# A change to a kernel

A Trainium2 kernel in Tile for eight cores. Each change is traced through the code before it is run; then its result is given, and at the end why.

## The inputs

From the reference program:

~~~python
D_MODEL = 1024
BATCH = 1
SEQ = 256
DEPTH = 2
N_Q_HEADS = 16
N_KV_HEADS = 2
HEAD_DIM = 64
WINDOW = 128
ATT_BLOCK = 128
GLA_HEADS = 4
GLA_DK = 128
GLA_DV = 256
GLA_RANK = 16
GLA_GATE_NORMALIZER = 16.0
GLA_CHUNK = 16
D_FF = 2816
N_MOD = 9
EPS = 1e-6
ATT_Q_W = N_Q_HEADS * HEAD_DIM
ATT_KV_W = N_KV_HEADS * HEAD_DIM
GLA_K_W = GLA_HEADS * GLA_DK
GLA_V_W = GLA_HEADS * GLA_DV
IN_SPLIT_SIZES = (ATT_Q_W, ATT_KV_W, ATT_KV_W, GLA_K_W, GLA_K_W, GLA_V_W, GLA_RANK, GLA_V_W, D_MODEL, D_MODEL)
IN_COLS = ATT_Q_W + 2 * ATT_KV_W + 2 * GLA_K_W + 2 * GLA_V_W + GLA_RANK + 2 * D_MODEL
kernel_name = 'hybrid_swa_gla_macaron_adaln'
_drawn_inputs = setup_float32
def setup_float32(seed: int = 0) -> dict:
    key = jax.random.key(0)
    ks = jax.random.split(key, 20)
    def w(k, shape, fan_in, gain=1.0):
        return jax.random.normal(k, shape, jnp.float32) * (gain * fan_in ** -0.5)
    def norm_gain(k, shape):
        return 1.0 + 0.02 * jax.random.normal(k, shape, jnp.float32)
    L = DEPTH
    return {
        'x': jax.random.normal(ks[0], (BATCH, SEQ, D_MODEL), jnp.float32),
        'c': jax.random.normal(ks[1], (BATCH, D_MODEL), jnp.float32),
        'ada_w': w(ks[2], (L, D_MODEL, N_MOD * D_MODEL), D_MODEL, 0.5),
        'ada_b': 0.02 * jax.random.normal(ks[3], (L, N_MOD * D_MODEL), jnp.float32),
        'norm1': norm_gain(ks[4], (L, D_MODEL)),
        'ffn1_w_in': w(ks[5], (L, D_MODEL, 2 * D_FF), D_MODEL),
        'ffn1_w_out': w(ks[6], (L, D_FF, D_MODEL), D_FF),
        'norm_mix': norm_gain(ks[7], (L, D_MODEL)),
        'mix_w_in': w(ks[8], (L, D_MODEL, IN_COLS), D_MODEL),
        'attn_sinks': jax.random.normal(ks[9], (L, N_Q_HEADS), jnp.float32),
        'gla_w_gate': w(ks[10], (L, GLA_RANK, GLA_K_W), GLA_RANK),
        'gla_b_gate': 0.1 * jax.random.normal(ks[11], (L, GLA_K_W), jnp.float32),
        'gla_out_norm': norm_gain(ks[12], (L, GLA_DV)),
        'mix_w_out': w(ks[13], (L, D_MODEL, D_MODEL), D_MODEL),
        'norm2': norm_gain(ks[14], (L, D_MODEL)),
        'ffn2_w_in': w(ks[15], (L, D_MODEL, 2 * D_FF), D_MODEL),
        'ffn2_w_out': w(ks[16], (L, D_FF, D_MODEL), D_FF),
        'final_norm': norm_gain(ks[17], (D_MODEL,)),
    }
def setup_float32(seed=0):
    import zlib
    import numpy as np
    out = dict(_drawn_inputs(seed))
    spreads = {}
    factors = {'norm1': 8.0,
     'norm_mix': 8.0,
     'attn_sinks': 64.0,
     'gla_b_gate': 7.801,
     'gla_out_norm': 8.0,
     'norm2': 8.0,
     'final_norm': 8.115}
    for name, (base, spread) in spreads.items():
        noise = np.random.default_rng([zlib.crc32(name.encode()), seed]).standard_normal(out[name].shape)
        drawn = base * np.exp(spread * noise) if base else spread * noise
        out[name] = __import__('jax').numpy.asarray(drawn.astype(out[name].dtype))
    for name, factor in factors.items():
        out[name] = (out[name] * factor).astype(out[name].dtype)
    return out
def setup_inputs():
    return {k: jnp.asarray(v).astype(jnp.bfloat16) for k, v in setup_float32(0).items()}
~~~

## The kernel

This version passes the check below. Parts that the changes do not touch are left out, as marked.

~~~python
import numpy as np
import concourse.bass as bass
from concourse import mybir
ALL = ("core_a", "core_b", "hbm")
G8 = [list(range(8))]
F32 = mybir.dt.float32
F16 = mybir.dt.float16
BF = mybir.dt.bfloat16
I32 = mybir.dt.int32
ACT = mybir.ActivationFunctionType
ALU = mybir.AluOpType
AX = mybir.AxisListType
EPS = 1e-6
D = 1024
FS = 352
W = 144
US = 16.0
def input_shard_spec():
    pair = ("core_a", "core_b")
    return {
        "x": (None, None, ALL),
        "norm1": (None, ALL),
        "norm_mix": (None, ALL),
        "norm2": (None, ALL),
        "final_norm": (ALL,),
        "ffn1_w_out": (None, ALL, None),
        "ffn2_w_out": (None, ALL, None),
        "attn_sinks": (None, ALL),
        "gla_w_gate": (None, None, pair),
        "gla_b_gate": (None, pair),
        "gla_out_norm": (None, "hbm"),
    }
def kernel(tc, ins, outs):
    nc = tc.nc
    from contextlib import ExitStack
    with ExitStack() as es:
        cst = es.enter_context(tc.sbuf_pool(name="cst", bufs=1))
        wpool = es.enter_context(tc.sbuf_pool(name="wts", bufs=1))
        rbuf = es.enter_context(tc.sbuf_pool(name="rbuf", bufs=1))
        wk = es.enter_context(tc.sbuf_pool(name="wk", bufs=2))
        xp = es.enter_context(tc.sbuf_pool(name="xp", bufs=1))
        pp = es.enter_context(tc.psum_pool(name="pp", bufs=1))
        v, a, pe, g, sp = nc.vector, nc.scalar, nc.tensor, nc.gpsimd, nc.sync
        shared = []
        def rb(shape, dt, name):
            t = rbuf.tile(shape, dt, name=name)
            shared.append(t[:])
            return t
        R = {}
# ... lines 50 to 52 left out
        def ssbuf(key, quad0):
            if quad0:
                t, q = sst[nslot[0]], 0
                nslot[0] += 1
            else:
                t, q = sst[nslot[1] // 3], 1 + nslot[1] % 3
                nslot[1] += 1
            R[key] = t[32 * q:32 * q + 8, :]
            P0[key] = 32 * q
# ... lines 62 to 77 left out
        sem_of = {k: cc.sems[i] for i, k in enumerate(R)}
        def gather(key, src, out=None, pat="R p f -> S p R f", a2a=False):
            out = (R[key] if key[0] in ("ss", "sg") else R[key][:]) if out is None else out
            kw = {"rearrange" if a2a else "repeat": pat}
            inc = cc.remote_dma_broadcast_einops(out, src, remote_sem=sem_of[key], **kw)
            cc.wait_inc(sem_of[key], inc, acquire=[out])
        EV = {}
        now = [0.0]
        pe_free = [0.0]
        banks = [pp.tile([128, 512], F32, name=f"bank{i}") for i in range(8)]
        free = list(banks)
        class St:
            def __init__(self, gen, clock, parent=None):
                self.gen, self.clock, self.parent = gen, clock, parent
                self.kids, self.block, self.send = 0, None, None
        streams = []
        def spawn(gen, clock=0.0, parent=None):
            streams.append(St(gen, clock, parent))
        def ready(st):
            if st.kids:
                return None
            if st.block is None:
                return st.clock
            kind, arg = st.block
            if kind == "until":
                t = EV.get(arg)
                return None if t is None else max(st.clock, t)
            return st.clock if len(free) >= arg else None
        def run():
            while streams:
                best = None
                for st in streams:
                    t = ready(st)
                    if t is not None and (best is None or t < best[0]):
                        best = (t, st)
                assert best is not None, [(s.block, s.clock) for s in streams]
                t, st = best
                st.clock = t
                val = None
                if st.block is not None and st.block[0] == "bank":
                    val = [free.pop(0) for _ in range(st.block[1])]
                st.block = None
                now[0] = t
                try:
                    y = st.gen.send(val)
                except StopIteration:
                    streams.remove(st)
                    if st.parent is not None:
                        st.parent.kids -= 1
                        st.parent.clock = max(st.parent.clock, st.clock)
                    continue
                if isinstance(y, list):
                    st.kids = len(y)
                    for gq in y:
                        spawn(gq, st.clock, st)
                elif isinstance(y, tuple) and y[0] == "pe":
                    pe_free[0] = max(st.clock, pe_free[0]) + y[1]
                    st.clock = pe_free[0]
                elif isinstance(y, tuple):
                    st.block = y
                else:
                    st.clock += y
        def done(key, d=0.0):
            EV[key] = now[0] + d
        pid_s = sp.partition_id()
        pid_a = a.partition_id()
        pid_v = v.partition_id()
        paced = []
        WINDOW = 3
        def load(out, in_):
            i = sp.dma_start(out=out, in_=in_)
            if len(paced) >= WINDOW:
                tc.add_manual_dep(
                    i.ins,
                    paced[-WINDOW].ins.name,
                    mybir.DependencyInfo(mybir.DependencyClass.Sync, mybir.DependencyReason.DATA),
                    reason="pace",
                )
            paced.append(i)
        vrow1 = cst.tile([12, 128], BF, name="vrow1")
        xrow = cst.tile([128, 2, 128], BF, name="xrow")
        a.dma_start(out=xrow[:], in_=ins["x"][0].rearrange("(t p) f -> p t f", p=128))
        a.dma_start(out=vrow1[0:8, :], in_=ins["c"][0].rearrange("(k p) -> k p", p=128))
        a.dma_start(out=vrow1[8:10, :], in_=ins["norm1"][:, :])
        a.dma_start(out=vrow1[10:12, :], in_=ins["ada_b"][0].rearrange("(j n) -> j n", n=1024)[0:2, bass.ds(pid_a * 128, 128)])
        ada01_t = wpool.tile([128, 2304], BF, name="ada", bufs=4)
        ada01 = ada01_t[:, 0:2048].rearrange("p (k j n) -> p k j n", k=8, j=2)
        for j in (1, 0):
            for kk in (0, 4):
                load(ada01[:, kk:kk + 4, j, :], ins["ada_w"][0].rearrange("(k p) n -> p k n", p=128)[:, kk:kk + 4, bass.ds(pid_s * 128 + j * 1024, 128)])
        vrow2 = cst.tile([32, 128], BF, name="vrow2")
        row = [0]
        def vec(src, n):
            r0 = row[0]
            a.dma_start(out=vrow2[r0:r0 + n, :], in_=src)
            row[0] += n
            return r0
        v_n = {1: vec(ins["norm_mix"][:, :], 2), 2: vec(ins["norm2"][:, :], 2)}
        v_fn = vec(ins["final_norm"][:].unsqueeze(0), 1)
        v_gn = vec(ins["gla_out_norm"][:, :], 2)
        v_bg = vec(ins["gla_b_gate"][:, :], 2)
        v_ab = {
            0: vec(ins["ada_b"][0, bass.ds(pid_a * 896 + 2048, 896)].rearrange("(j n) -> j n", n=128), 7),
            1: vec(ins["ada_b"][1, bass.ds(pid_a * 1152, 1152)].rearrange("(j n) -> j n", n=128), 9),
        }
        NV = row[0]
        sinkb = cst.tile([128, 2, 2], BF, name="sinkb")
        a.dma_start(out=sinkb[:], in_=ins["attn_sinks"][:, :].partition_broadcast(128))
        wg = cst.tile([128, 2, 128], BF, name="wg")
        a.dma_start(out=wg[64:80], in_=ins["gla_w_gate"][:, :, :].rearrange("l r n -> r l n"))
        ptab = np.zeros((8, 8, 1), np.float32)
        for r in range(8):
            for q in range(8):
                ptab[r, q, :] = 1.0 if r // 2 == q // 2 else 0.0
        ptab_d = nc.inline_tensor(ptab, name="pairtab")
        pairm = cst.tile([8, 1], F32, name="pairm")
        a.dma_start(out=pairm[:], in_=ptab_d[bass.ds(pid_a, 1)].squeeze(0))
        WT = {}
        def load_ffn_in(l, s):
            src = ins["ffn1_w_in" if s == 0 else "ffn2_w_in"][l]
            t = wpool.tile([128, 8, 2, FS], BF, name="wi", bufs=3)
            WT["wi", l, s] = t
            s3 = src.rearrange("(k p) n -> p k n", p=128)
            for kk in range(0, 8, 2):
                for gu in (0, 1):
                    load(t[:, kk:kk + 2, gu, :], s3[:, kk:kk + 2, bass.ds(pid_s * FS + gu * 2816, FS)])
                    yield 0.55
            done(("wi", l, s), 1.5)
        def load_ffn_out(l, s):
            src = ins["ffn1_w_out" if s == 0 else "ffn2_w_out"][l]
            t = wpool.tile([128, 3, 1024], BF, name="wo", bufs=2)
            WT["wo", l, s] = t
            v.memset(t[0:32, 2, :], 0.0)
            load(t[:, 0, :], src[0:128])
            yield 0.8
            load(t[:, 1, :], src[128:256])
            yield 0.8
            load(t[32:128, 2, :], src[256:352])
            yield 0.7
            done(("wo", l, s), 1.5)
        def load_ada(l):
            n = 896 if l == 0 else 1152
            off = 2048 if l == 0 else 0
            s3 = ins["ada_w"][l].rearrange("(k p) n -> p k n", p=128)
            WT["ada", l] = []
            for k in range(0, 8, 2):
                tb = wpool.tile([128, 2304], BF, name="ada", bufs=4)
                t = tb[:, 0:2 * n].rearrange("p (j n) -> p j n", j=2)
                for j in (0, 1):
                    load(t[:, j:j + 1, :], s3[:, k + j:k + j + 1, bass.ds(pid_s * n + off, n)])
                    yield 0.7 if l == 0 else 0.9
                WT["ada", l].append(t)
            done(("ada", l), 1.5)
        def load_slot(t, i, w, s3, col):
            for kk in (0, 4):
                load(t[:, kk:kk + 4, i, w], s3[:, kk:kk + 4, col])
                yield 0.73
        def load_mix(l):
            s3 = ins["mix_w_in"][l].rearrange("(k p) n -> p k n", p=128)
            T = [wpool.tile([128, 8, 3, 128], BF, name=f"wm{i}", bufs=1) for i in range(3)]
            WT["wm", l] = T
            full = slice(0, 128)
            v.memset(T[0][:, :, 0, 80:128], 0.0)
            load(T[0][:, :, 0, 64:80], s3[:, :, 3328:3344])
            yield 0.5
            yield from load_slot(T[0], 0, slice(0, 64), s3, bass.ds((pid_s >> 2) * 64 + 1152, 64))
            yield from load_slot(T[0], 1, full, s3, bass.ds((pid_s >> 1) * 128 + 1280, 128))
            yield from load_slot(T[0], 2, full, s3, bass.ds((pid_s >> 1) * 128 + 1792, 128))
            done(("wm", l, 0), 1.5)
            yield from load_slot(T[1], 0, full, s3, bass.ds(pid_s * 128 + 2304, 128))
            yield from load_slot(T[1], 1, full, s3, bass.ds(pid_s * 128, 128))
            yield from load_slot(T[1], 2, slice(0, 64), s3, bass.ds((pid_s >> 2) * 64 + 1024, 64))
            v.tensor_copy(T[1][:, :, 2, 64:128], T[1][:, :, 2, 0:64])
            done(("wm", l, 1), 1.5)
            yield from load_slot(T[2], 0, full, s3, bass.ds(pid_s * 128 + 3344, 128))
            yield from load_slot(T[2], 1, full, s3, bass.ds(pid_s * 128 + 4368, 128))
            yield from load_slot(T[2], 2, full, s3, bass.ds(pid_s * 128 + 5392, 128))
            done(("wm", l, 2), 1.5)
        def load_mix_out(l):
            t = wpool.tile([128, 8, 128], BF, name="wmo", bufs=2)
            WT["wmo", l] = t
            s3 = ins["mix_w_out"][l].rearrange("(k p) n -> p k n", p=128)
            for kk in (0, 4):
                load(t[:, kk:kk + 4, :], s3[:, kk:kk + 4, bass.ds(pid_s * 128, 128)])
                yield 0.73
            done(("wmo", l), 1.5)
        def loads():
            yield from load_ffn_in(0, 0)
            yield from load_ffn_out(0, 0)
            yield from load_ada(0)
            yield from load_mix(0)
            yield from load_mix_out(0)
            yield ("until", ("ada used", 0))
            yield from load_ada(1)
            yield from load_ffn_in(0, 2)
            yield ("until", ("o", 0, 0, 1))
            yield from load_ffn_out(0, 2)
            yield from load_ffn_in(1, 0)
            yield ("until", ("i", 0, 1, 1))
            yield from load_mix(1)
            yield ("until", ("o", 0, 2, 1))
            yield from load_ffn_out(1, 0)
            yield from load_mix_out(1)
            yield from load_ffn_in(1, 2)
            yield ("until", ("o", 1, 0, 1))
            yield from load_ffn_out(1, 2)
        one32 = cst.tile([128, 128], F32, name="one32")
        v.memset(one32[:], 1.0)
        oneb = cst.tile([128, 1], BF, name="oneb")
        v.memset(oneb[:], 1.0)
        oneh = cst.tile([128, 128], F16, name="oneh")
        v.memset(oneh[:], 1.0)
        nhalf = cst.tile([128, 1], F32, name="nhalf")
        v.memset(nhalf[:], -0.5)
        zerob = cst.tile([128, 128], BF, name="zerob")
        v.memset(zerob[:], 0.0)
        id32 = cst.tile([128, 128], F32, name="id32")
        g.affine_select(out=id32[:], in_=one32[:], pattern=[[-1, 128]], compare_op=ALU.is_equal, fill=0.0, base=0, channel_multiplier=1)
        idb = cst.tile([128, 128], BF, name="idb")
        v.tensor_copy(idb[:], id32[:])
        idh = cst.tile([128, 128], F16, name="idh")
        v.tensor_copy(idh[:], id32[:])
        dummy = cst.tile([1, 2], F32, name="dummy")
        v.memset(dummy[:], 0.0)
        def preload(func):
            a.activation(dummy[:, 0:1], dummy[:, 1:2], func)
        def tt(out, i0, i1, op):
            v.tensor_tensor(out, i0, i1, op)
        def stt(out, i0, s, i1, op0, op1):
            v.scalar_tensor_tensor(out, i0, s, i1, op0, op1)
        preload(ACT.Silu)
        X = {}
        xps = banks[0][:].bitcast(BF)
        for h in range(2):
            pe.transpose(xps[:, 128 * h:128 * h + 128], xrow[:, h, :], idb[:])
        for h in range(2):
            X[h] = xp.tile([128, 128], F32, name=f"x{h}", bufs=2)
            v.tensor_copy(X[h][:], xps[:, 128 * h:128 * h + 128])
        vp = banks[1][:].bitcast(BF)
        pe.transpose(vp[:, 0:12], vrow1[:], idb[0:12, 0:12])
        vc1 = cst.tile([128, 12], F32, name="vc1")
        v.tensor_copy(vc1[:], vp[:, 0:12])
        cond32 = cst.tile([128, 8], F32, name="cond32")
        a.activation(cond32[:], vc1[:, 0:8], ACT.Silu)
        cond = cst.tile([128, 8, 2], BF, name="cond")
        v.tensor_copy(cond[:, :, 0], cond32[:])
        v.tensor_tensor(cond[:, :, 1], cond32[:], cond[:, :, 0], ALU.subtract)
        nrm = cst.tile([128, 7], F32, name="nrm")
        v.tensor_scalar(nrm[:, 0:2], vc1[:, 8:10], 1.0 / US, None, ALU.mult)
        vc = cst.tile([128, NV], F32, name="vc")
        sink = cst.tile([128, 2, 2], F32, name="sink")
        nsink = cst.tile([128, 2, 2], F32, name="nsink")
        nbg = cst.tile([128, 2], F32, name="nbg")
        maskb = cst.tile([128, 256], BF, name="maskb")
        gmask = cst.tile([128, 128], F32, name="gmask")
        at16 = [cst.tile([128, 128], F16, name=f"at16{h}") for h in range(2)]
        qz = [cst.tile([128, 2, 128], F16, name=f"qz{h}") for h in range(2)]
        def late_consts():
            pe.transpose(vp[:, 128:128 + NV], vrow2[0:NV, :], idb[0:NV, 0:NV])
            v.tensor_copy(vc[:], vp[:, 128:128 + NV])
            v.tensor_scalar(nrm[:, 2:7], vc[:, 0:5], 1.0 / US, None, ALU.mult)
            v.tensor_scalar(nbg[:], vc[:, v_bg:v_bg + 2], -1.0, None, ALU.mult)
            v.tensor_copy(sink[:], sinkb[:])
            v.tensor_scalar(nsink[:], sink[:], -1.0, None, ALU.mult)
            g.affine_select(out=maskb[:, 128:256], in_=zerob[:], pattern=[[-1, 128]], compare_op=ALU.is_ge, fill=-1e30, base=0, channel_multiplier=1)
            g.affine_select(out=maskb[:, 0:128], in_=zerob[:], pattern=[[1, 128]], compare_op=ALU.is_gt, fill=-1e30, base=0, channel_multiplier=-1)
            g.affine_select(out=gmask[:], in_=one32[:], pattern=[[1, 128]], compare_op=ALU.is_ge, fill=0.0, base=0, channel_multiplier=-1)
            for h in range(2):
                v.memset(at16[h][:], 0.0)
                v.memset(qz[h][:], 0.0)
        NRM = lambda l, s: nrm[:, 2 * s + l:2 * s + l + 1]
        FN = nrm[:, 6:7]
        LAT = 2.2
        def wt(name, h, shape, dt, bufs=1):
            return wk.tile(shape, dt, name=f"{name}{h}", bufs=bufs)
        def send_row(key, h, src):
            sq = wt("sq", h, [128, 128], BF)
            a.activation(sq[:], src, ACT.Square)
            (b,) = yield ("bank", 1)
            pe.matmul(b[0:1, 0:128], oneb[:], sq[:], start=True, stop=True)
            srow = wt("srow", h, [1, 128], F32, 2)
            v.tensor_copy(srow[:], b[0:1, 0:128])
            free.append(b)
            gather(key, srow[:], pat="R p f -> S (R p) f")
        def rstd(rhs, key, c1, c2, h):
            bks = yield ("bank", 2)
            pe.matmul(bks[0][:, 0:1], R[key], rhs, start=True, stop=True)
            ms = wt("msc", h, [128, 2], F32, 2)
            v.tensor_scalar(ms[:, 0:1], bks[0][:, 0:1], c1, c2, ALU.mult, ALU.add)
            free.append(bks[0])
            g.tensor_tensor(ms[:, 1:2], ms[:, 0:1], nhalf[:], ALU.pow)
            dg = wt("dg", h, [128, 128], F16)
            v.tensor_scalar(dg[:], idh[:], ms[:, 1:2], None, ALU.mult)
            pe.matmul(bks[1][:, 0:128], oneh[:], dg[:], start=True, stop=True)
            return bks[1]
        def recv_ss(key, h):
            b = yield from rstd(one32[P0[key]:P0[key] + 8, 0:1], key, 1.0 / (D * US * US), EPS / (US * US), h)
            rs = wt("rs", h, [128, 128], F32)
            a.copy(rs[:], b[:, 0:128])
            free.append(b)
            return rs
        MOD = {}
        def ada_mm(block, nb, name, pet):
            (b,) = yield ("bank", 1)
            p = b[:, 0:2 * nb].rearrange("p (i t) -> p i t", t=2)
            for i in range(nb):
                for k in range(8):
                    pe.matmul(p[:, i, :], block(i, k), cond[:, k, :], start=(k == 0), stop=(k == 7))
                yield ("pe", pet)
            m = cst.tile([128, nb], F32, name=name)
            t = cst.tile([128, nb], F32, name=name + "t")
            v.tensor_copy(t[:], p[:, :, 0])
            tt(m[:], t[:], p[:, :, 1], ALU.add)
            free.append(b)
            return m
        def set_A(l, s, sc, sh):
            A = cst.tile([128, 1], F32, name=f"A{l}{s}")
            stt(A[:], sc, 1.0, NRM(l, s), ALU.add, ALU.mult)
            MOD["A", l, s] = A[:]
            MOD["sh", l, s] = sh
        def set_gA(l, s, nxt):
            t = cst.tile([128, 1], F32, name=f"gA{l}{s}")
            tt(t[:], MOD["g", l, s], MOD["A", nxt[0], nxt[1]] if nxt[0] < 2 else FN, ALU.mult)
            MOD["gA", l, s] = t[:]
        def ada_rest(l):
            yield ("until", ("ada", l))
            nb = 7 if l == 0 else 9
            tiles = WT["ada", l]
            m = yield from ada_mm(lambda i, k: tiles[k // 2][:, k % 2, 128 * i:128 * i + 128], nb, f"modp{l}", 0.45)
            done(("ada used", l))
            mb = cst.tile([128, nb], F32, name=f"modb{l}")
            tt(mb[:], m[:], vc[:, v_ab[l]:v_ab[l] + nb], ALU.add)
            gather(("mod", l), mb[:])
            yield 1.8
            own = cst.tile([128, nb], F32, name=f"own{l}")
            flat = R["mod", l][:].rearrange("p r i -> p (r i)").rearrange("p (j f) -> p j f", f=8)
            v.tensor_copy(own[:], flat[:, :, bass.ds(pid_v, 1)].rearrange("p j o -> p (j o)"))
            j0 = 2 if l == 0 else 0
            col = lambda j: own[:, j - j0:j - j0 + 1]
            if l == 1:
                set_A(l, 0, col(1), col(0))
            set_A(l, 1, col(4), col(3))
            set_A(l, 2, col(7), col(6))
            for s, j in ((0, 2), (2, 8)):
                gt = cst.tile([128, 1], F32, name=f"g{l}{s}")
                v.tensor_scalar(gt[:], col(j), 0.5, None, ALU.mult)
                MOD["g", l, s] = gt[:]
            MOD["g", l, 1] = col(5)
            set_gA(l, 0, (l, 1))
            set_gA(l, 1, (l, 2))
            if l == 1:
                set_gA(0, 2, (1, 0))
                set_gA(1, 2, (2, 0))
            done(("mod", l))
        def prep_x(l, s, h):
            nl, ns = (l, s + 1) if s < 2 else (l + 1, 0)
            yield ("until", ("mod", min(nl, 1)))
            xA = wt("xA", h, [128, 128], F32)
            v.tensor_scalar(xA[:], X[h][:], MOD["A", nl, ns] if nl < 2 else FN, None, ALU.mult)
            u = wt("us", h, [128, W], F16, 2)
            if h == 0 and nl < 2:
                a.copy(u[:, 128:129], MOD["sh", nl, ns])
            return xA, u, nl, ns
        def finish_x(l, s, h, prep, y, b):
            xA, u, nl, ns = prep
            n = 129 if h == 0 and nl < 2 else 128
            stt(u[:, 0:128], y, MOD["gA", l, s], xA[:], ALU.mult, ALU.add)
            key = ("u", nl, ns, h)
            gather(key, u[:, 0:n], out=R[key][:, :, 0:n])
            xn = xp.tile([128, 128], F32, name=f"x{h}", bufs=2)
            stt(xn[:], y, MOD["g", l, s], X[h][:], ALU.mult, ALU.add)
            X[h] = xn
            free.append(b)
            yield from send_row(("ss", nl, ns, h), h, xn[:])
            yield LAT
        def scaled(p, rs, n, name, h, bufs=1):
            t = wt(name, h, [128, 3, 128], F32, bufs)
            tt(t[:, 0:n, :], p[:, :, 0:128], rs[:, 0:128].unsqueeze(1).to_broadcast([128, n, 128]), ALU.mult)
            return t
        BIAS = {}
        def bias_of(key, p, h, n):
            if h == 0:
                b = cst.tile([128, n], F32, name="b_" + "".join(map(str, key)))
                v.tensor_copy(b[:], p[:, :, 128])
                BIAS[key] = b
                done(("bias",) + key)
            else:
                yield ("until", ("bias",) + key)
            return BIAS[key]
        OFF = (0, 128, FS - 128)
        def ffn(l, s, h):
# ... lines 469 to 471 left out
            N = 129 if h == 0 else 128
# ... lines 473 to 491 left out
            yield ("until", ("wo", l, s))
            wo = WT["wo", l, s]
            ys = wt("ys", h, [128, 8, 128], F16)
            bks = yield ("bank", 2)
            for q in range(2):
                p = bks[q][:].rearrange("p (j n) -> p j n", n=128)
                for j in range(4):
                    for m in range(3):
                        pe.matmul(p[:, j, :], wo[:, m, 128 * (4 * q + j):128 * (4 * q + j) + 128], hid[:, m, :], start=(m == 0), stop=(m == 2))
                yield ("pe", 0.8)
                a.copy(ys[:, 4 * q:4 * q + 2, :], p[:, 0:2, :])
                v.tensor_copy(ys[:, 4 * q + 2:4 * q + 4, :], p[:, 2:4, :])
                free.append(bks[q])
            yield 0.4
            gather(("y", l, s, h), ys[:], pat="R p S f -> S p R f", a2a=True)
            done(("o", l, s, h))
            prep = yield from prep_x(l, s, h)
            yield LAT
# ... lines 510 to 513 left out
            yield from finish_x(l, s, h, prep, b[:, 0:128], b)
        def to_tok(src, t):
            (b,) = yield ("bank", 1)
            p = b[:].bitcast(F16)[:, 0:128]
            pe.transpose(p, src, idh[:])
            a.copy(t[:], p)
            free.append(b)
        KALL, VTOK, STATE = {}, {}, {}
        def mixer(l, h):
            u = R["u", l, 1, h]
            N = 129 if h == 0 else 128
            T, Bv = [], []
            preload(ACT.Softplus)
            bk = []
            C = {}
            for q in range(3):
                yield ("until", ("wm", l, q))
                wm = WT["wm", l][q]
                (b,) = yield ("bank", 1)
                p = b[:, 0:396].rearrange("p (i n) -> p i n", n=132)
                bk.append((b, p))
                for i in range(3):
                    for k in range(8):
                        pe.matmul(p[:, i, 0:N], wm[:, k, i, :], u[:, k, 0:N], start=(k == 0), stop=(k == 7))
                    yield ("pe", 0.53)
                    if q == 2 and i == 0:
                        yield from gate_decay(l, h, C)
                if q == 0:
                    C["rs"] = yield from recv_ss(("ss", l, 1, h), h)
                bb = yield from bias_of((l, 1, q), p, h, 3)
                C["b", q] = bb
                C["t", q] = scaled(p, C["rs"], 3, f"t{q}", h)
                free.append(b)
                if q == 0:
                    C["vl"] = wt("vl", h, [128, 128], F16)
                    v.tensor_scalar(C["vl"][:], C["t", 0][:, 0, :], bb[:, 0:1], None, ALU.add)
                if q == 1:
                    C["vb"] = wt("vb", h, [128, 128], F16)
                    a.activation(C["vb"][:], C["t", 1][:, 0, :], ACT.Identity, bias=bb[:, 0:1])
            done(("i", l, 1, h))
            yield [gla(l, h, C), attn(l, h, C), gates(l, h, C)]
            P, osb, ya, sig = C["P"], C["osb"], C["ya"], C["sig"]
            rso = yield from rstd(pairm[:], ("sg", l, h), 1.0 / 256, EPS, h)
            yield 1.5
            stt(P[:], P[:], vc[:, v_gn + l:v_gn + l + 1], rso[:, 0:128], ALU.mult, ALU.mult)
            free.append(rso)
            m16 = wt("m16", h, [128, 128], F16)
            tt(m16[:], C["mg"][:], P[:], ALU.add)
            yield 0.6
            gather(("m", l, h), m16[:])
            prep = yield from prep_x(l, 1, h)
            yield ("until", ("wmo", l))
            yield LAT
            wmo = WT["wmo", l]
            (b,) = yield ("bank", 1)
            for k in range(8):
                pe.matmul(b[:, 0:128], wmo[:, k, :], R["m", l, h][:, k, :], start=(k == 0), stop=(k == 7))
            yield ("pe", 0.53)
            preload(ACT.Silu)
            yield from finish_x(l, 1, h, prep, b[:, 0:128], b)
        def gate_decay(l, h, C):
            (b,) = yield ("bank", 1)
            pe.matmul(b[:, 0:128], wg[64:80, l, :], C["vl"][64:80, :], start=True, stop=True)
            spl = wt("spl", h, [128, 128], F32)
            a.activation(spl[:], b[:, 0:128], ACT.Softplus, bias=nbg[:, l:l + 1], scale=-1.0)
            free.append(b)
            preload(ACT.Exp)
            C["Gc"] = wt("Gc", h, [128, 128], F32)
            v.tensor_tensor_scan(C["Gc"][:], one32[:], spl[:], 0.0, ALU.mult, ALU.add)
        def gla(l, h, C):
# ... lines 584 to 635 left out
            if h == 0:
# ... lines 637 to 646 left out
                STATE[l] = xp.tile([128, 128], F16, name="state")
# ... lines 648 to 651 left out
        def attn(l, h, C):
            t1, b1 = C["t", 1], C["b", 1]
            if h == 0:
                KALL[l] = xp.tile([128, 256], F16, name="kall")
# ... lines 656 to 662 left out
            VTOK[l, h] = xp.tile([128, 128], F16, name=f"vat{h}")
# ... lines 664 to 703 left out
            v.tensor_copy(pts[:, 1, 0:nk], pt[:, 1, 0:nk])
            free.append(b)
            yield 0.4
            (b,) = yield ("bank", 1)
# ... lines 708 to 711 left out
            yield 0.3
            yield ("until", ("sig", l, h))
            C["ya"] = None
            C["mg"] = wt("mg", h, [128, 128], F32)
            tt(C["mg"][:], b[:, 0:128], C["sig"][:, 1, :], ALU.mult)
            free.append(b)
            yield 0.3
        def gates(l, h, C):
# ... lines 720 to 728 left out
            C["sig"] = sig
            done(("sig", l, h), 0.3)
            P = wt("P", h, [128, 128], F32)
            yield 0.5
            stt(P[:], t2[:, 0, :], b2[:, 0:1], sig[:, 0, :], ALU.add, ALU.mult)
            yield 0.3
            tt(P[:], P[:], sig[:, 2, :], ALU.mult)
            yield ("until", ("osb", l, h))
            tt(P[:], P[:], C["osb"][:], ALU.mult)
            C["P"] = P
            yield 0.3
        free[:] = banks[2:]
        def start():
            for h in range(2):
                yield from send_row(("ss", 0, 0, h), h, X[h][:])
            m01 = yield from ada_mm(lambda i, k: ada01[:, k, i, :], 2, "m01", 0.4)
            m01b = cst.tile([128, 2], F32, name="m01b")
            tt(m01b[:], m01[:], vc1[:, 10:12], ALU.add)
            set_A(0, 0, m01b[:, 1:2], m01b[:, 0:1])
            for h in range(2):
                u = wt("us", h, [128, W], F16, 2)
                v.tensor_scalar(u[:, 0:128], X[h][:], MOD["A", 0, 0], None, ALU.mult)
                n = 128
                if h == 0:
                    v.tensor_copy(u[:, 128:129], MOD["sh", 0, 0])
                    n = 129
                gather(("u", 0, 0, h), u[:, 0:n], out=R["u", 0, 0, h][:, :, 0:n])
            late_consts()
            free.extend(banks[0:2])
            yield 6.0
            spawn(half(0), now[0])
            spawn(half(1), now[0] + 0.5)
            spawn(ada_rest(0), now[0])
            spawn(ada_rest(1), now[0])
        def half(h):
            for l in range(2):
                yield from ffn(l, 0, h)
                yield from mixer(l, h)
                yield from ffn(l, 2, h)
            key = ("ss", 2, 0, h)
            (b,) = yield ("bank", 1)
            pe.matmul(b[:, 0:1], R[key], one32[P0[key]:P0[key] + 8, 0:1], start=True, stop=True)
            ms = wt("msf", h, [128, 2], F32)
            v.tensor_scalar(ms[:, 0:1], b[:, 0:1], 1.0 / (D * US * US), EPS / (US * US), ALU.mult, ALU.add)
            free.append(b)
            g.tensor_tensor(ms[:, 1:2], ms[:, 0:1], nhalf[:], ALU.pow)
            (b,) = yield ("bank", 1)
            p = b[:].bitcast(F16).rearrange("p (r n) -> p r n", r=8)
            for r in range(8):
                pe.transpose(p[:, r, :], R["u", 2, 0, h][:, r, :], idh[:])
            yield ("pe", 0.6)
            ot = wt("ys", h, [128, 8, 128], BF)
            a.activation(ot[:, 0:4, :], p[:, 0:4, :], ACT.Copy, scale=ms[:, 1:2])
            v.tensor_scalar(ot[:, 4:8, :], p[:, 4:8, :], ms[:, 1:2], None, ALU.mult)
            sp.dma_start(out=outs[0][0, 128 * h:128 * h + 128, :], in_=ot[:].rearrange("p r f -> p (r f)"))
        spawn(loads(), 3.0)
        spawn(start(), 0.0)
        run()
~~~

## The check

Each version is built for the chip and then run in the instruction-level simulator with its race detector on. The run must end, and the outputs must be finite and agree with the reference within bounds. A version can fail by a data race, a semaphore race, a deadlock, NaN or inf, wrong values, a read of memory that it has not written, or a refusal by the build. The simulator fills memory that was never written with NaN and refuses most reads of bytes that still belong to an earlier tile. Tile gives a tile its slot at its first write; tiles of one tag take their slots in the order in which the code first writes them, while other ready work may be reordered; a deadlock over slots is found when the kernel is built. The race detector takes semaphore waits and drains, with what follows from them, as order. Queue order serves between TensorE's matmuls and transposes, except in the row-tile case below; on another engine it does not order a compute instruction's write after an earlier compute instruction's read, whatever the distance. It also counts as data races, when nothing orders them, two engines on one PSUM bank and 32-partition quadrant, reads included; two matmuls from different row tiles of one tiling mode into one bank and quadrant; and two Pool instructions in which different Q7 cores both read or both write the same 16 partitions, the cores being counted from each operand's start partition. A wait on an engine's compute instruction covers its earlier compute instructions. Most reads of SBUF or PSUM bytes last written under another tensor's name are refused, padding included.

## Change 1, to the kernel above

~~~diff
--- before.py
+++ after.py
@@ -15,6 +15,7 @@
 FS = 352
 W = 144
 US = 16.0
+MAN = {mybir.EngineType.Activation}
 def input_shard_spec():
     pair = ("core_a", "core_b")
     return {
@@ -154,22 +155,24 @@
                     reason="pace",
                 )
             paced.append(i)
-        vrow1 = cst.tile([12, 128], BF, name="vrow1")
+        vrow1 = cst.tile([10, 128], BF, name="vrow1")
+        vrow0 = cst.tile([2, 128], BF, name="vrow0")
         xrow = cst.tile([128, 2, 128], BF, name="xrow")
+        a.dma_start(out=vrow1[0:8, :], in_=ins["c"][0].rearrange("(k p) -> k p", p=128))
         a.dma_start(out=xrow[:], in_=ins["x"][0].rearrange("(t p) f -> p t f", p=128))
-        a.dma_start(out=vrow1[0:8, :], in_=ins["c"][0].rearrange("(k p) -> k p", p=128))
         a.dma_start(out=vrow1[8:10, :], in_=ins["norm1"][:, :])
-        a.dma_start(out=vrow1[10:12, :], in_=ins["ada_b"][0].rearrange("(j n) -> j n", n=1024)[0:2, bass.ds(pid_a * 128, 128)])
         ada01_t = wpool.tile([128, 2304], BF, name="ada", bufs=4)
         ada01 = ada01_t[:, 0:2048].rearrange("p (k j n) -> p k j n", k=8, j=2)
         for j in (1, 0):
             for kk in (0, 4):
                 load(ada01[:, kk:kk + 4, j, :], ins["ada_w"][0].rearrange("(k p) n -> p k n", p=128)[:, kk:kk + 4, bass.ds(pid_s * 128 + j * 1024, 128)])
+        sp.dma_start(out=vrow0[:], in_=ins["ada_b"][0].rearrange("(j n) -> j n", n=1024)[0:2, bass.ds(pid_s * 128, 128)])
         vrow2 = cst.tile([32, 128], BF, name="vrow2")
         row = [0]
+        small = []
         def vec(src, n):
             r0 = row[0]
-            a.dma_start(out=vrow2[r0:r0 + n, :], in_=src)
+            small.append((vrow2[r0:r0 + n, :], src))
             row[0] += n
             return r0
         v_n = {1: vec(ins["norm_mix"][:, :], 2), 2: vec(ins["norm2"][:, :], 2)}
@@ -177,37 +180,45 @@
         v_gn = vec(ins["gla_out_norm"][:, :], 2)
         v_bg = vec(ins["gla_b_gate"][:, :], 2)
         v_ab = {
-            0: vec(ins["ada_b"][0, bass.ds(pid_a * 896 + 2048, 896)].rearrange("(j n) -> j n", n=128), 7),
-            1: vec(ins["ada_b"][1, bass.ds(pid_a * 1152, 1152)].rearrange("(j n) -> j n", n=128), 9),
+            0: vec(ins["ada_b"][0, bass.ds(pid_s * 896 + 2048, 896)].rearrange("(j n) -> j n", n=128), 7),
+            1: vec(ins["ada_b"][1, bass.ds(pid_s * 1152, 1152)].rearrange("(j n) -> j n", n=128), 9),
         }
         NV = row[0]
         sinkb = cst.tile([128, 2, 2], BF, name="sinkb")
-        a.dma_start(out=sinkb[:], in_=ins["attn_sinks"][:, :].partition_broadcast(128))
+        small.append((sinkb[:], ins["attn_sinks"][:, :].partition_broadcast(128)))
         wg = cst.tile([128, 2, 128], BF, name="wg")
-        a.dma_start(out=wg[64:80], in_=ins["gla_w_gate"][:, :, :].rearrange("l r n -> r l n"))
+        small.append((wg[64:80], ins["gla_w_gate"][:, :, :].rearrange("l r n -> r l n")))
         ptab = np.zeros((8, 8, 1), np.float32)
         for r in range(8):
             for q in range(8):
                 ptab[r, q, :] = 1.0 if r // 2 == q // 2 else 0.0
         ptab_d = nc.inline_tensor(ptab, name="pairtab")
         pairm = cst.tile([8, 1], F32, name="pairm")
-        a.dma_start(out=pairm[:], in_=ptab_d[bass.ds(pid_a, 1)].squeeze(0))
+        small.append((pairm[:], ptab_d[bass.ds(pid_s, 1)].squeeze(0)))
         WT = {}
+        WO = [wpool.tile([128, 3, 1024], BF, name=f"wo{i}") for i in range(2)]
+        WM = [wpool.tile([128, 8, 3, 128], BF, name=f"wm{i}") for i in range(3)]
         def load_ffn_in(l, s):
             src = ins["ffn1_w_in" if s == 0 else "ffn2_w_in"][l]
             t = wpool.tile([128, 8, 2, FS], BF, name="wi", bufs=3)
             WT["wi", l, s] = t
             s3 = src.rearrange("(k p) n -> p k n", p=128)
+            if (l, s) == (0, 0):
+                while len(small) > 8:
+                    o_, i_ = small.pop(0)
+                    sp.dma_start(out=o_, in_=i_)
             for kk in range(0, 8, 2):
                 for gu in (0, 1):
                     load(t[:, kk:kk + 2, gu, :], s3[:, kk:kk + 2, bass.ds(pid_s * FS + gu * 2816, FS)])
+                    if small:
+                        o_, i_ = small.pop(0)
+                        sp.dma_start(out=o_, in_=i_)
                     yield 0.55
             done(("wi", l, s), 1.5)
         def load_ffn_out(l, s):
             src = ins["ffn1_w_out" if s == 0 else "ffn2_w_out"][l]
-            t = wpool.tile([128, 3, 1024], BF, name="wo", bufs=2)
+            t = WO[s // 2]
             WT["wo", l, s] = t
-            v.memset(t[0:32, 2, :], 0.0)
             load(t[:, 0, :], src[0:128])
             yield 0.8
             load(t[:, 1, :], src[128:256])
@@ -223,21 +234,20 @@
             for k in range(0, 8, 2):
                 tb = wpool.tile([128, 2304], BF, name="ada", bufs=4)
                 t = tb[:, 0:2 * n].rearrange("p (j n) -> p j n", j=2)
+                WT["ada", l].append(t)
                 for j in (0, 1):
                     load(t[:, j:j + 1, :], s3[:, k + j:k + j + 1, bass.ds(pid_s * n + off, n)])
                     yield 0.7 if l == 0 else 0.9
-                WT["ada", l].append(t)
-            done(("ada", l), 1.5)
+                    done(("ada", l, k + j), 1.5)
         def load_slot(t, i, w, s3, col):
             for kk in (0, 4):
                 load(t[:, kk:kk + 4, i, w], s3[:, kk:kk + 4, col])
                 yield 0.73
         def load_mix(l):
             s3 = ins["mix_w_in"][l].rearrange("(k p) n -> p k n", p=128)
-            T = [wpool.tile([128, 8, 3, 128], BF, name=f"wm{i}", bufs=1) for i in range(3)]
+            T = WM
             WT["wm", l] = T
             full = slice(0, 128)
-            v.memset(T[0][:, :, 0, 80:128], 0.0)
             load(T[0][:, :, 0, 64:80], s3[:, :, 3328:3344])
             yield 0.5
             yield from load_slot(T[0], 0, slice(0, 64), s3, bass.ds((pid_s >> 2) * 64 + 1152, 64))
@@ -247,7 +257,6 @@
             yield from load_slot(T[1], 0, full, s3, bass.ds(pid_s * 128 + 2304, 128))
             yield from load_slot(T[1], 1, full, s3, bass.ds(pid_s * 128, 128))
             yield from load_slot(T[1], 2, slice(0, 64), s3, bass.ds((pid_s >> 2) * 64 + 1024, 64))
-            v.tensor_copy(T[1][:, :, 2, 64:128], T[1][:, :, 2, 0:64])
             done(("wm", l, 1), 1.5)
             yield from load_slot(T[2], 0, full, s3, bass.ds(pid_s * 128 + 3344, 128))
             yield from load_slot(T[2], 1, full, s3, bass.ds(pid_s * 128 + 4368, 128))
@@ -263,8 +272,8 @@
             done(("wmo", l), 1.5)
         def loads():
             yield from load_ffn_in(0, 0)
+            yield from load_ada(0)
             yield from load_ffn_out(0, 0)
-            yield from load_ada(0)
             yield from load_mix(0)
             yield from load_mix_out(0)
             yield ("until", ("ada used", 0))
@@ -281,6 +290,8 @@
             yield from load_ffn_in(1, 2)
             yield ("until", ("o", 1, 0, 1))
             yield from load_ffn_out(1, 2)
+        def preload(func):
+            a.activation(dummy[:, 0:1], dummy[:, 1:2], func)
         one32 = cst.tile([128, 128], F32, name="one32")
         v.memset(one32[:], 1.0)
         oneb = cst.tile([128, 1], BF, name="oneb")
@@ -298,14 +309,16 @@
         idh = cst.tile([128, 128], F16, name="idh")
         v.tensor_copy(idh[:], id32[:])
         dummy = cst.tile([1, 2], F32, name="dummy")
-        v.memset(dummy[:], 0.0)
-        def preload(func):
-            a.activation(dummy[:, 0:1], dummy[:, 1:2], func)
+        g.memset(dummy[:], 0.0)
+        preload(ACT.Silu)
         def tt(out, i0, i1, op):
             v.tensor_tensor(out, i0, i1, op)
         def stt(out, i0, s, i1, op0, op1):
             v.scalar_tensor_tensor(out, i0, s, i1, op0, op1)
-        preload(ACT.Silu)
+        vp = banks[1][:].bitcast(BF)
+        pe.transpose(vp[:, 0:10], vrow1[:], idb[0:10, 0:10])
+        vc1 = cst.tile([128, 12], F32, name="vc1")
+        v.tensor_copy(vc1[:, 0:10], vp[:, 0:10])
         X = {}
         xps = banks[0][:].bitcast(BF)
         for h in range(2):
@@ -313,10 +326,6 @@
         for h in range(2):
             X[h] = xp.tile([128, 128], F32, name=f"x{h}", bufs=2)
             v.tensor_copy(X[h][:], xps[:, 128 * h:128 * h + 128])
-        vp = banks[1][:].bitcast(BF)
-        pe.transpose(vp[:, 0:12], vrow1[:], idb[0:12, 0:12])
-        vc1 = cst.tile([128, 12], F32, name="vc1")
-        v.tensor_copy(vc1[:], vp[:, 0:12])
         cond32 = cst.tile([128, 8], F32, name="cond32")
         a.activation(cond32[:], vc1[:, 0:8], ACT.Silu)
         cond = cst.tile([128, 8, 2], BF, name="cond")
@@ -333,6 +342,9 @@
         at16 = [cst.tile([128, 128], F16, name=f"at16{h}") for h in range(2)]
         qz = [cst.tile([128, 2, 128], F16, name=f"qz{h}") for h in range(2)]
         def late_consts():
+            for i in range(2):
+                g.memset(WO[i][0:32, 2, :], 0.0)
+            g.memset(WM[0][:, :, 0, 80:128], 0.0)
             pe.transpose(vp[:, 128:128 + NV], vrow2[0:NV, :], idb[0:NV, 0:NV])
             v.tensor_copy(vc[:], vp[:, 128:128 + NV])
             v.tensor_scalar(nrm[:, 2:7], vc[:, 0:5], 1.0 / US, None, ALU.mult)
@@ -377,12 +389,14 @@
             free.append(b)
             return rs
         MOD = {}
-        def ada_mm(block, nb, name, pet):
+        def ada_mm(block, nb, name, pet, wait=None):
             (b,) = yield ("bank", 1)
             p = b[:, 0:2 * nb].rearrange("p (i t) -> p i t", t=2)
-            for i in range(nb):
-                for k in range(8):
-                    pe.matmul(p[:, i, :], block(i, k), cond[:, k, :], start=(k == 0), stop=(k == 7))
+            for k in range(8):
+                if wait is not None:
+                    yield ("until", wait + (k,))
+                for i in range(nb):
+                    pe.matmul(p[:, i, :], block(i, k), cond[:, k, :], start=(k == 0 and i == 0), stop=(k == 7))
                 yield ("pe", pet)
             m = cst.tile([128, nb], F32, name=name)
             t = cst.tile([128, nb], F32, name=name + "t")
@@ -400,10 +414,10 @@
             tt(t[:], MOD["g", l, s], MOD["A", nxt[0], nxt[1]] if nxt[0] < 2 else FN, ALU.mult)
             MOD["gA", l, s] = t[:]
         def ada_rest(l):
-            yield ("until", ("ada", l))
+            yield ("until", ("ada", l, 0))
             nb = 7 if l == 0 else 9
             tiles = WT["ada", l]
-            m = yield from ada_mm(lambda i, k: tiles[k // 2][:, k % 2, 128 * i:128 * i + 128], nb, f"modp{l}", 0.45)
+            m = yield from ada_mm(lambda i, k: tiles[k // 2][:, k % 2, 128 * i:128 * i + 128], nb, f"modp{l}", 0.4, ("ada", l))
             done(("ada used", l))
             mb = cst.tile([128, nb], F32, name=f"modb{l}")
             tt(mb[:], m[:], vc[:, v_ab[l]:v_ab[l] + nb], ALU.add)
@@ -534,7 +548,10 @@
                 bk.append((b, p))
                 for i in range(3):
                     for k in range(8):
-                        pe.matmul(p[:, i, 0:N], wm[:, k, i, :], u[:, k, 0:N], start=(k == 0), stop=(k == 7))
+                        w = wm[:, k, i, :]
+                        if q == 1 and i == 2:
+                            w = wm[:, k, i, 0:64].unsqueeze(1).to_broadcast([128, 2, 64])
+                        pe.matmul(p[:, i, 0:N], w, u[:, k, 0:N], start=(k == 0), stop=(k == 7))
                     yield ("pe", 0.53)
                     if q == 2 and i == 0:
                         yield from gate_decay(l, h, C)
@@ -741,7 +758,9 @@
         def start():
             for h in range(2):
                 yield from send_row(("ss", 0, 0, h), h, X[h][:])
-            m01 = yield from ada_mm(lambda i, k: ada01[:, k, i, :], 2, "m01", 0.4)
+            m01 = yield from ada_mm(lambda i, k: ada01[:, k, i, :], 2, "m01", 0.1)
+            pe.transpose(vp[:, 64:66], vrow0[:], idb[0:2, 0:2])
+            v.tensor_copy(vc1[:, 10:12], vp[:, 64:66])
             m01b = cst.tile([128, 2], F32, name="m01b")
             tt(m01b[:], m01[:], vc1[:, 10:12], ALU.add)
             set_A(0, 0, m01b[:, 1:2], m01b[:, 0:1])
@@ -781,6 +800,7 @@
             a.activation(ot[:, 0:4, :], p[:, 0:4, :], ACT.Copy, scale=ms[:, 1:2])
             v.tensor_scalar(ot[:, 4:8, :], p[:, 4:8, :], ms[:, 1:2], None, ALU.mult)
             sp.dma_start(out=outs[0][0, 128 * h:128 * h + 128, :], in_=ot[:].rearrange("p r f -> p (r f)"))
-        spawn(loads(), 3.0)
-        spawn(start(), 0.0)
-        run()
+        spawn(loads(), 6.0)
+        spawn(start(), 6.0)
+        with tc.manual_schedule(engines=MAN):
+            run()
~~~

### Trace

1. Hunks in order.
- `MAN` names the Activation engine.
- `vrow1` shrinks to 10 rows; a new `vrow0` [2,128] takes the two `ada_b` rows through `sp`.
- `vec` now appends to `small`; `sinkb`, `wg` and `pairm` are also appended. `pid_a` becomes `pid_s` in those sources.
- `WO` and `WM` become fixed tiles under tags wo0, wo1, wm0 to wm2. `load_ffn_in(0,0)` issues the `small` entries.
- `load_ffn_out` and `load_mix` lose their memsets and the copy into slot 2 of `T[1]`.
- `load_ada` gives one event per k, and `loads` moves ada before wo.
- `preload` moves up and `dummy` is set by `g`. The `vp` transpose shrinks to 10 and moves ahead of `xps`.
- `late_consts` gets three `g.memset` calls.
- `ada_mm` runs k outside i, with one start; `ada_rest` waits per k.
- The mixer's (q=1, i=2) weight becomes a broadcast operand.
- `start` uses pet 0.1 and transposes `vrow0` into `vp[:, 64:66]`.
- Both streams start at 6.0, and `run()` sits inside `manual_schedule`.

2. `vrow1`/`vrow0`. `vrow1[0:8]` and `vrow1[8:10]` fill all ten rows before `pe.transpose(vp[:, 0:10], vrow1[:], idb[0:10, 0:10])`. `vrow0` is written by an `sp.dma_start` before `run()`, so the transpose in `start` finds both rows. Output columns 0:10 and 64:66 are even counts on 4-byte boundaries, so each pair of the 2-byte transpose fills one aligned word. `vc1[:, 10:12]` is written right before the `m01b` add; the earlier users take only columns 0:10. Closed.

3. Is `dummy` ready for `preload(ACT.Silu)`? `g.memset(dummy[:], 0.0)` precedes it in the code, and `preload` reads the name only when called. Closed.

4. `ada_mm` accumulation. For nb=2: at k=0, i=0 has start=True, and i=1 has start=False. The Trainium skill, page PSUM, states that a start matmul clears the bits over the whole bank on the quadrants it writes, while a matmul without it overwrites where the bit is clear. Output is 128 partitions, so all four quadrants are cleared; columns 2:4 at k=0 overwrite, and k=1 to 7 add. With nb=9, columns 2:18 behave alike. The bank is held out of `free` meanwhile, so no other group clears it. The sums are right.

5. Per-k events. `wait + (k,)` gives ("ada", l, k), and `done(("ada", l, k + j), 1.5)` covers 0 to 7 for k=0,2,4,6. `WT["ada", l].append(t)` comes before the first event, and `tiles` is the same list object, so index k//2 exists when its event fires. Closed.

6. Tag "ada", four slots. `ada01_t` has one, and `load_ada(0)` takes three more at clocks 10.4, 11.8, 13.2; the fourth, at 14.6, needs `ada01_t` released. Its readers in `start` are issued by clock 6.8, and they do not depend on that load. `load_ada(1)` waits for ("ada used", 0). No slot cycle appears here.

7. Fixed tiles. `late_consts` writes `WO[i][0:32, 2, :]` and `WM[0][:, :, 0, 80:128]`; the loads of `WO` and `WM` write only the other parts of those regions (32:128 of slab 2; columns 0:80). Do the readers come later? The ffn readers start after `yield 6.0` in `start`. GpSimd writes SBUF only. The removed `T[1]` copy left columns 64:128 unwritten, and the mixer's operand is now `wm[:, k, i, 0:64]` broadcast to two copies: 128 stationary columns with a step of 0, all from written bytes. Closed.

8. `small`: who issues the DMAs, and before which read? Rows of `vrow2`: norm_mix 0:2, norm2 2:4, final_norm 4, gla_out_norm 5:7, gla_b_gate 7:9, ada_b[0] 9:16, ada_b[1] 16:25; then `sinkb`, `wg`, `pairm`. There are ten entries, and NV = 25. None is issued before `run()`. `while len(small) > 8` pops two, then each of eight loads pops one, with `yield 0.55` between them.

9. The two streams by hand. Both have clock 6.0; `t < best[0]` is strict, so `loads`, spawned first, goes first. It issues norm_mix, norm2, a load and final_norm; its clock becomes 6.55. Then `start` at 6.0 runs `send_row` for h=0 and h=1, whose only yields are ("bank", 1); six banks are free, so the clock stays 6.0. `ada_mm` takes a bank and yields ("pe", 0.1) eight times; `pe_free` begins at 0.0, so the clock goes 6.1, 6.2, up to 6.8. At 6.55 `loads` runs once: a load, gla_out_norm, clock 7.1. At 6.8 `start` is smaller than 7.1 and resumes.

10. Does anything after `ada_mm` let `loads` in before `late_consts`? After the `m01b` add, `set_A` and the `h` loop with `gather` contain no yield; `late_consts()` is a plain call, and `yield 6.0` comes after it. So `late_consts` is traced at 6.8, when four of ten entries have been issued. The remaining pops come at 7.1 (gla_b_gate), 7.65 (ada_b[0]), 8.2 (ada_b[1]), 8.75 (`sinkb`), 9.3 (`wg`) and 9.85 (`pairm`).

11. Consequence. `pe.transpose(vp[:, 128:128 + NV], vrow2[0:NV, :], idb[0:NV, 0:NV])` reads rows 7:25, which have no earlier writer in the trace. Dependencies are taken from the access history in the order of the code, so the later DMAs become writes after that read, not writers for it. In the passing code every `vec` DMA stood before `run()`. `v.tensor_copy(sink[:], sinkb[:])` is worse: `sinkb` has no write at all yet, hence no slot at that point.

12. Could the scheduler hoist the SP DMAs ahead? A write after a read is held behind the read, so the order is fixed; it holds on any schedule. The unwritten rows are NaN in the simulator, and through `vc` `nbg` and the `ada_b` sums depend on them. `wg` and `pairm` are read only in the mixer, after 12.8, and are fine.

13. `manual_schedule` keeps Activation in traced order. The traced ACT order follows the generator clocks, as do the producers of its operands; no cycle is visible, though parts of ffn, gla, attn and gates are left out.

14. Weighing. Steps 8 to 11 give a certain fault on every schedule: `vrow2` rows 7:25 and all of `sinkb` are read before any writer. It is met in `late_consts`, ahead of any output, and nothing else found fails. The forecast is a read of memory never written; NaN would only be its later shape.

Verdict before the run: it reads memory that it has not written, or goes out of bounds (chance of passing: 4 in 100).

### Result

The version was refused by the build.

~~~text
AssertionError: matmul: the stationary operand (lhsT) lowers to [[3072, 128], [0, 2], [1, 64]], which must be a [K, M] pattern with exactly one free dimension (got 3 dims including the partition dim); slice or rearrange lhsT so its free dims merge (the compiler back end: "RHS AP can only have one free dimension")
~~~

## Trying a fix

The message refuses a stationary operand [[3072, 128], [0, 2], [1, 64]]. 3072 is the partition row of a `wm` tile, 8 * 3 * 128; [0, 2] and [1, 64] come from the change's `wm[:, k, i, 0:64].unsqueeze(1).to_broadcast([128, 2, 64])` at q=1, i=2. A step of 0 cannot merge with a step of 1, so two free dimensions remain where one is allowed; step 7 wrongly closed this. This repair supplies 128 plain columns: the `tensor_copy` into columns 64:128 returns before the event ("wm", l, 1), and the matmul takes `wm[:, k, i, :]`. No other printed `lhsT` is broadcast. Steps 8 to 11 also hold: `late_consts` reads eight `small` entries when four are issued. Draining down to 2 issues all eight first and leaves `wg` and `pairm` interleaved.

~~~diff
--- before.py
+++ after.py
@@ -205,5 +205,5 @@
             s3 = src.rearrange("(k p) n -> p k n", p=128)
             if (l, s) == (0, 0):
-                while len(small) > 8:
+                while len(small) > 2:
                     o_, i_ = small.pop(0)
                     sp.dma_start(out=o_, in_=i_)
@@ -258,4 +258,5 @@
             yield from load_slot(T[1], 1, full, s3, bass.ds(pid_s * 128, 128))
             yield from load_slot(T[1], 2, slice(0, 64), s3, bass.ds((pid_s >> 2) * 64 + 1024, 64))
+            v.tensor_copy(T[1][:, :, 2, 64:128], T[1][:, :, 2, 0:64])
             done(("wm", l, 1), 1.5)
             yield from load_slot(T[2], 0, full, s3, bass.ds(pid_s * 128 + 3344, 128))
@@ -549,8 +550,5 @@
                 for i in range(3):
                     for k in range(8):
-                        w = wm[:, k, i, :]
-                        if q == 1 and i == 2:
-                            w = wm[:, k, i, 0:64].unsqueeze(1).to_broadcast([128, 2, 64])
-                        pe.matmul(p[:, i, 0:N], w, u[:, k, 0:N], start=(k == 0), stop=(k == 7))
+                        pe.matmul(p[:, i, 0:N], wm[:, k, i, :], u[:, k, 0:N], start=(k == 0), stop=(k == 7))
                     yield ("pe", 0.53)
                     if q == 2 and i == 0:
~~~

The stationary operand becomes 128 contiguous columns, all written by load and copy, as in the passing kernel. `loads` goes first at clock 6.0, so rows 0:25 of `vrow2` and `sinkb` have writers before `late_consts` at 6.8; `wg` and `pairm` follow at 6.0 and 6.55. No tile grows. The risk left is what the build had not reached: the manual Activation order against slots, and the interleaved groups of `ada_mm`. That leaves a pass more likely than not. Chance of passing: 72 in 100.

The patched version stopped with an error in the simulator.

~~~text
concourse.bass_interp.WorkerFailure: Worker process crashed during simulation: 1 (exit code 1), 3 (exit code 1), 4 (exit code 1), 5 (exit code 1), 7 (exit code 1), 8 (exit code 1)
Worker 1 raised RuntimeError: I-272: start=False matmul into bank4_152 outside an open accumulation group in that PSUM bank (none started, already stopped, or the data belongs to another group): missing start=True?
(The other workers' errors are in this exception's `raised`, and on stderr.)
~~~

### A second try, on top of the first

The build now passes, so the first fault is gone and one it hid shows. The message names a `start=False` matmul in `bank4_152` outside an open group. With `free` at `banks[2:]`, the two `send_row` calls pop `bank2` and `bank3`, and `ada_mm` for "m01" pops `bank4`. The change gives this bank one start, at k=0, i=0, but keeps `stop=(k == 7)` for every i. At k=7 the matmul of i=0 stops the group, and that of i=1 follows with `start=False`: the message's "already stopped". The same slip would hit 6 matmuls with nb=7 and 8 with nb=9. One start needs one stop, on the bank's last matmul, k=7 and i=nb-1. A start per i with k outside would clear other columns' bits; putting i outside would undo the change's order.

~~~diff
--- before.py
+++ after.py
@@ -398,5 +398,5 @@
                     yield ("until", wait + (k,))
                 for i in range(nb):
-                    pe.matmul(p[:, i, :], block(i, k), cond[:, k, :], start=(k == 0 and i == 0), stop=(k == 7))
+                    pe.matmul(p[:, i, :], block(i, k), cond[:, k, :], start=(k == 0 and i == 0), stop=(k == 7 and i == nb - 1))
                 yield ("pe", pet)
             m = cst.tile([128, nb], F32, name=name)
~~~

The group stays open from the first matmul to the last, and `v.tensor_copy(t[:], p[:, :, 0])` comes after the stop. At k=0 the later columns find cleared bits and overwrite, so the sums hold. The same line serves nb=2, 7 and 9. The main risk is that the simulator ties a group to the columns of its start matmul and refuses k=0, i=1 too; the rest of the run is also untried. No tile or slot changes. Chance of passing: 77 in 100.

The patched version passed the check.

The run confirms that one start and one stop per bank satisfy the simulator, and the check passed; the patched version was not run on a chip. The first try cures the refused operand. The second try moves only the stop flag, which a chip ignores, so it quiets the simulator's check and leaves the sums as they were. Together the tries give up the removal of the Vector copy and, for the third to the eighth `small` entries, the interleaving with loads. The changed drain count was never run alone, so its need is not proven. The first forecast lists `ada_mm` as unreached by the build, yet the build traces its "m01" call before the mixer.

## Why change 1 failed

The message gives the deciding rule: a stationary operand may have one free dimension. Before the change, the load filled columns 0:64, the copy filled columns 64:128, and a plain slice read both halves as one run.

The second fault breaks a rule from the simulator's message: a matmul with `start=False` must fall inside an accumulation group that is still open in its bank. Before the change, each i had its own start and stop around its eight k steps, so no matmul followed a stop without a new start. The Trainium skill, page PSUM, states that the mark on the last matmul has no observable effect on hardware, so this second refusal rests on the simulator's account of groups. Step 4's sums hold either way.

On a chip. The build refuses this version, so no program exists and nothing reaches a chip.

The trace in hindsight. Step 7 went wrong: "128 stationary columns with a step of 0, all from written bytes. Closed." It checked who wrote the bytes and assumed that any pattern of 128 columns may be stationary. The other printed stationary slices, such as `wo[:, m, ...]` and `ada01[:, k, i, :]`, each have one free dimension, a hint that this form was new.

Step 4 followed the start flags and the written bits and left out the stops. Listing k=7 for nb=2 would have shown a stop at i=0 with i=1 still to come.

Steps 8 to 11 recount correctly. The fault they find is likely but was not run: the build stopped first, and the first try mended it together with the operand. Step 14 should have ranked a build refusal ahead of it. The patched version does not have it, since all eight entries that `late_consts` needs are issued at 6.0.

To carry over. When a change replaces a copied weight block by a broadcast view, write the matmul's stationary operand as step and count pairs and check that its free dims merge into one. That the bytes are written does not make the pattern legal. When a change reorders matmuls that share a bank, list the stop flags as well as the starts.
